# A change to a kernel

A Trainium2 kernel in raw Bass. Each change is traced through the code before it is run; then its result is given, and at the end why.

## The inputs

From the reference program:

~~~python
D_MODEL = 1024
BATCH = 1
SEQ = 1024
DEPTH = 1
N_MIXERS = 4
EPS = 1e-6
CONV_WIDTH = 31
HGRN_EXPAND = 128
HGRN_HEADS = D_MODEL // HGRN_EXPAND
HGRN_CHUNK = 64
POOL_WINDOWS = (2, 4, 8, 16)
POOL_GROUPS = len(POOL_WINDOWS)
POOL_DIM = D_MODEL // POOL_GROUPS
SB_HEADS = 16
SB_HEAD_DIM = D_MODEL // SB_HEADS
SB_BLOCK = 128
MOE_GROUPS = 4
MOE_EXPERTS_PER_GROUP = 8
MOE_EXPERTS = MOE_GROUPS * MOE_EXPERTS_PER_GROUP
MOE_TOP_K = 2
MOE_HIDDEN = D_MODEL // 2
MOE_BLOCK = 128
ATT_HEADS = 8
ATT_KV_HEADS = 2
ATT_HEAD_DIM = 128
ATT_GROUP = ATT_HEADS // ATT_KV_HEADS
ROPE_THETA = 500000.0
ROPE_FRACTION = 4
IDX_HEADS = 4
IDX_DIM = 64
TOPK_MAX = 256
Q_BLOCK = 128
SSM_EXPAND = 2
SSM_D_INNER = SSM_EXPAND * D_MODEL
SSM_HEAD_DIM = 64
SSM_HEADS = SSM_D_INNER // SSM_HEAD_DIM
SSM_GROUPS = 4
SSM_STATE = 128
SSM_CONV = 4
SSM_CHUNK = 128
N_BRANCHES = 2
ATT_Q_DIM = ATT_HEADS * ATT_HEAD_DIM
ATT_KV_DIM = ATT_KV_HEADS * ATT_HEAD_DIM
IDX_ROT_DIM = IDX_DIM // ROPE_FRACTION
def setup_inputs(seed=0):
    out = dict(first_inputs(seed))
    for name, value in second_inputs(seed + 1).items():
        if name != "x":
            out[name + "_2"] = value
    return out
def setup_inputs(seed=0):
    import zlib
    import numpy as np
    out = dict(_drawn_inputs(seed))
    spreads = {}
    factors = {'ada_b': 2.866,
     'norm_mix_g': 4.386,
     'norm_ffn_g': 2.873,
     'conv_b_in': 8.0,
     'conv_b_dw': 7.505,
     'conv_ln_g': 4.34,
     'conv_ln_b': 8.0,
     'moe_b_rg': 8.0,
     'moe_b_re': 8.0,
     'ada_b_2': 8.0,
     'q_norm_g_2': 8.0,
     'k_norm_g_2': 8.0,
     'idx_k_ln_g_2': 8.0,
     'idx_k_ln_b_2': 154.79,
     'conv_b_2': 8.0,
     'd_skip_2': 5.383,
     'ssm_norm_g_2': 3.398}
    for name, (base, spread) in spreads.items():
        noise = np.random.default_rng([zlib.crc32(name.encode()), seed]).standard_normal(out[name].shape)
        drawn = base * np.exp(spread * noise) if base else spread * noise
        out[name] = jnp.asarray(drawn.astype(out[name].dtype))
    for name, factor in factors.items():
        out[name] = (out[name] * factor).astype(out[name].dtype)
    return out
~~~

## The kernel

This version passes the check below. Parts that the changes do not touch are left out, as marked.

~~~python
import numpy as np
from contextlib import ExitStack
import concourse.bass as bass
from concourse import mybir
F32 = mybir.dt.float32
I32 = mybir.dt.int32
U32 = mybir.dt.uint32
BF16 = mybir.dt.bfloat16
F16 = mybir.dt.float16
ALU = mybir.AluOpType
ACT = mybir.ActivationFunctionType
AX = mybir.AxisListType
P = 128
D = 1024
S = 1024
KC = D // P
TT = S // P
HALF = 512
EPS = 1e-6
CONV = 31
GROUPS, PER_GROUP = 4, 8
EXPERTS = GROUPS * PER_GROUP
FFN = D // 2
ROUTE_ROWS = 2 * S // P + EXPERTS
BLOCK = P // 2
SLOT_BLOCKS = 2 * S // BLOCK + EXPERTS
TABLE_ROWS = SLOT_BLOCKS + 1
HEADS, KV_HEADS, HD = 8, 2, 128
IDX_HEADS, IDX_DIM = 4, 64
TOPK = 256
# ... lines 31 to 33 left out
GW = HPG * SSM_HD
# ... lines 35 to 40 left out
EARLY_GATES = 8
EARLY_Z = 2
W_UP = 256.0
# ... lines 44 to 61 left out
    freq = [np.power(500000.0, -(2.0 * np.arange(n // 2) / n)) for n in (HD // 4, IDX_DIM // 4)]
# ... lines 63 to 75 left out
        self.nc, self.ctx, self.ins, self.sems = nc, ctx, ins, []
    def sb(self, name, shape, dtype=F32, ctx=None):
        return (ctx or self.ctx).enter_context(self.nc.sbuf_tensor(name, shape, dtype))
    def ps(self, name, shape, dtype=F32, ctx=None):
        return (ctx or self.ctx).enter_context(self.nc.psum_tensor(name, shape, dtype))
    def sem(self, name):
        self.sems.append(self.nc.alloc_semaphore(name))
        return self.sems[-1]
# ... lines 84 to 89 left out
    def pv(self, name, i=0, n=1):
        at = PV_AT[name] + i
        return self.params[:, at:at + n]
def chain(eng, sem):
    count = [0]
    def step(ins):
        count[0] += 1
        ins.then_inc(sem, 1)
        eng.wait_ge(sem, count[0])
    return step
def product(nc, out, lhsT, rhs, start, stop):
    (lh, ll), (rh, rl) = lhsT, rhs
    nc.tensor.matmul(out, lhsT=lh, rhs=rh, start=start, stop=False)
    nc.tensor.matmul(out, lhsT=lh, rhs=rl, start=False, stop=False)
    return nc.tensor.matmul(out, lhsT=ll, rhs=rh, start=False, stop=stop)
def part(pair, *index):
    return tuple(pair[(slice(None), n, *index)] for n in range(2))
# ... lines 107 to 124 left out
def modulation_products(k, step, w, sums, j, rows=range(KC)):
    for c in rows:
        scale = k.csilu[:, int(j >= 6 * D // HALF), c:c + 1]
# ... lines 128 to 138 left out
        last = k.nc.tensor.matmul(out[:, col:col + 1], lhsT=sums[:, m * P:(m + 1) * P],
                                  rhs=k.const("ones")[:, 0:1], start=True, stop=True)
# ... lines 141 to 147 left out
    nc, ins = k.nc, k.ins
# ... lines 149 to 159 left out
        dve_step = k.sem("mod_dve_step")
# ... lines 161 to 266 left out
def high_part(nc, out, w):
    return nc.scalar.activation(out, w, ACT.Copy, scale=W_UP)
def low_part(nc, out, w, high):
    return nc.vector.scalar_tensor_tensor(out, in0=w, scalar=W_UP, in1=high, op0=ALU.mult, op1=ALU.subtract)
# ... lines 271 to 274 left out
    nc, ins = k.nc, k.ins
    with ExitStack() as ctx:
        w, w_in = k.cw, k.cw_in
        ada_slot = k.late_slot
        ws, high, low = k.cws, k.cws_high, k.cws_low
        b_up, b_ph = k.sb("cb_up", [P, KC], ctx=ctx), k.sb("cb_ph", [P, CG, KC], ctx=ctx)
        u, sig = k.sb("cu", [P, S], ctx=ctx), k.steps[:, :, :, :].rearrange("p n t h -> p (n t h)")[:, 0:S]
# ... lines 282 to 292 left out
        h_high, h_low = k.sem("c_h_high"), k.sem("c_h_low")
        ada_in, ada_used = k.sem("c_ada_in"), k.sem("c_ada_used")
        mm_done, sig_done, u_done, small, dve_step = (k.sem(f"c_{n}") for n in ("mm", "sig", "u", "small", "dve"))
        u_high, u_low, u_stored, y_out, y_stored = (k.sem(f"c_{n}") for n in (
            "u_high", "u_low", "u_stored", "y_out", "y_stored"))
        u_in, y_in = [k.sem(f"c_u_in{i}") for i in range(2)], [k.sem(f"c_y_in{i}") for i in range(2)]
        part_means, shift_sb, centred, squared, summed = (k.sem(f"c_{n}") for n in (
            "part_means", "shift_sb", "centred", "squared", "summed"))
# ... lines 301 to 305 left out
        last = KC - 1
# ... lines 307 to 432 left out
            def split(i):
                act.wait_ge(w_in[i % 2], 32 * (i // 2 + 1))
                if i >= 2:
                    act.wait_ge(mm_done, i - 1)
                high_part(nc, ws[:, 0, i % 2], w[:, i % 2]).then_inc(high, 1)
# ... lines 438 to 476 left out
            def split(i):
                dve.wait_ge(high, i + 1)
                low_part(nc, ws[:, 1, i % 2].rearrange("p a c q -> p (a c q)"),
                         w[:, i % 2].rearrange("p a c q -> p (a c q)"),
                         ws[:, 0, i % 2].rearrange("p a c q -> p (a c q)")).then_inc(low, 1)
# ... lines 482 to 557 left out
    nc, ins, w = k.nc, k.ins, k.next_w
# ... lines 559 to 562 left out
        sb = lambda n, s, d=F32: k.sb(f"f_{n}", s, d, ctx=ctx)
# ... lines 564 to 580 left out
        w_in = [k.sem(f"f_w_in{c}") for c in range(KC)]
        ada_in = [k.sem(f"f_ada_in{i}") for i in range(3)]
        (mean_done, mean_free, centred, squared, sq_used, var_sb, std_done, scaled, activated, h_high, h_low) = (
            k.sem(f"f_{n}") for n in ("mean_done", "mean_free", "centred", "squared", "sq_used", "var_sb", "std_done",
                                      "scaled", "activated", "h_high", "h_low"))
        (gain_ready, bias_mm, gate_mm, gate_sb, high, low, mm_done, gated_done, added) = (
            k.sem(f"f_{n}") for n in ("gain_ready", "bias_mm", "gate_mm", "gate_sb", "high", "low", "mm_done",
                                      "gated_done", "added"))
# ... lines 589 to 593 left out
        k.x_stored = nc.alloc_semaphore("x_stored")
        block = ctx.enter_context(nc.Block())
        y = lambda h, c: k.y[:, c, h * HALF:(h + 1) * HALF]
        hT = lambda n, h, c: k.hT[:, n, c, h * HALF:(h + 1) * HALF]
# ... lines 598 to 923 left out
            def normalise(t):
                act.wait_ge(row_rstd, t + 1)
                if t == 0:
                    act.wait_ge(low, KC)
                    act.wait_ge(ada_used, 2)
                if t >= 4:
                    act.wait_ge(k.normed_stored[t % 4], 16 * (t // 4))
                    act.wait_ge(turned, 2 * (t - 3))
                nc.scalar.activation(normed[:, t % 4, :].rearrange("p (c q) -> p q c", c=KC),
                                     k.x_tok[:, t, :].rearrange("p (q c) -> p q c", c=KC), ACT.Copy, scale=ss[:, t:t + 1]) \
                    .then_inc(normed_ready, 1)
                act.wait_ge(normed_ready, t + 1)
                act.dma_start(k.normed_dram[t * P:(t + 1) * P, :], normed[:, t % 4, :]).then_inc(k.normed_stored[t % 4], 16)
# ... lines 937 to 1004 left out
def router_stage(k):
    nc, ins = k.nc, k.ins
    NL = GROUPS + EXPERTS
    with ExitStack() as ctx:
        sb = lambda n, s, d=F32: k.sb(f"r_{n}", s, d, ctx=ctx)
# ... lines 1010 to 1015 left out
        c1, m1, m2, e2, gp = (sb(n, [P, TT]) for n in ("c1", "m1", "m2", "e2", "gp"))
        cnt, nb, cum, start, one = (sb(n, [P, EXPERTS]) for n in ("cnt", "nb", "cum", "start", "one"))
        dfull = sb("dfull", [P, TT, EXPERTS])
        dest_f, blk, low = sb("dest_f", [P, 2, TT]), sb("blk", [P, 2, TT]), sb("low", [P, 2, TT])
# ... lines 1020 to 1027 left out
        mask_ready, pos_done, hot, tab_done, tables16, dve_step = (k.sem(f"r_{n}") for n in (
            "mask_ready", "pos_done", "hot", "tab_done", "tables16", "dve_step"))
        desc_g, desc_e = rows[:, 0:GROUPS], rows[:, GROUPS:NL]
# ... lines 1031 to 1036 stand in the diff
            load_down(k, sp, 2)
# ... lines 1038 to 1141 left out
            nc.gpsimd.tensor_copy(before16[:, :], k.const("before")).then_inc(tables16, 1)
            nc.gpsimd.tensor_copy(ones16[:, :], k.const("ones")).then_inc(tables16, 1)
WEIGHT_SLOTS = 3
UNIT = KC * FFN
# ... lines 1146 to 1157 left out
def alloc_expert_weights(k):
# ... lines 1159 to 1162 left out
    k.g_in, k.u_in, k.d_in = ([k.nc.alloc_semaphore(f"m_{n}_in{i}") for i in range(WEIGHT_SLOTS)] for n in ("g", "u", "d"))
# ... lines 1164 to 1172 left out
def experts_stage(k):
# ... lines 1174 to 1176 left out
    with ExitStack() as ctx:
        sb = lambda n, s, d=F32: k.sb(f"m_{n}", s, d, ctx=ctx)
# ... lines 1179 to 1186 left out
        x_in, idx_ready, xt_done, xt_sb, gu_done, sg_done, hid_done, ht_done, ht_sb, y_done, y_read, y_stored = (
# ... lines 1188 to 1193 stand in the diff
        def end(eng, e):
            return eng.value_load(k.block_end[0:1, e:e + 1], min_val=e + 1, max_val=SLOT_BLOCKS)
# ... lines 1196 to 1248 left out
        def _(pe):
# ... lines 1250 to 1288 left out
            for e in range(EXPERTS):
                behind = end(pe, e)
                pe.wait_ge(k.g_in[e % WEIGHT_SLOTS], 16 * (e // WEIGHT_SLOTS + 1))
# ... lines 1292 to 1298 left out
                first = behind
# ... lines 1300 to 1305 stand in the diff
                    nc.scalar.activation(sg[:, i, :], gu_ps[i][g_rows, 0:FFN // 2], ACT.Silu).then_inc(sg_done, 1)
# ... lines 1307 to 1310 left out
                act.wait_ge(y_read, n + 2)
# ... lines 1312 to 1322 stand in the diff
                dve.wait_ge(xt_done, n + 1)
                for c in range(KC):
# ... lines 1325 to 1330 stand in the diff
                for i in range(2):
# ... lines 1332 to 1336 left out
                dve.wait_ge(y_stored, 32 * n + 32)
                nc.vector.tensor_tensor(y[:, :], y_ps[:, :], k.gate_half[:, :], ALU.mult).then_inc(y_read, 1)
def alloc_routing(k, ctx):
    k.dest = k.sb("dest", [P, 2, TT], U32, ctx=ctx)
    k.row_gain, k.row_gain_in, k.row_gain_out = (k.sb("row_gain", [P, 2, KC], ctx=ctx), k.nc.alloc_semaphore("row_gain_in"),
                                                 k.nc.alloc_semaphore("row_gain_out"))
# ... lines 1343 to 1346 left out
    k.block_end = k.sb("block_end", [P, EXPERTS], I32, ctx=ctx)
# ... lines 1348 to 1361 left out
ROPE_A, ROPE_I = HD // 4 // 2, IDX_DIM // 4 // 2
# ... lines 1363 to 1370 left out
def tokens_stage(k):
    nc, ins = k.nc, k.ins
    with ExitStack() as ctx:
        sb = lambda n, s, d=F32: k.sb(f"q_{n}", s, d, ctx=ctx)
# ... lines 1375 to 1378 left out
        final = cells(k, rest_at + KC * rest, D)
# ... lines 1380 to 1384 left out
        full = cells(k, 3 * S, S).rearrange("p (c q) -> p c q", c=KC)
        row0, row1 = sb("row0", [P, 2, D]), sb("row1", [P, D])
        stat, rstd = sb("stat", [P, 2, 2]), sb("rstd", [P, 2, 2])
        sums = sb("sums", [P, 2, 2])
# ... lines 1389 to 1399 stand in the diff
            .rearrange("p (a b d) -> p a b d", a=2, b=2)
# ... lines 1401 to 1415 stand in the diff
        gain, shift = k.gain[:, 2 * KC:3 * KC], k.mod[:, 6 * KC:7 * KC]
        bank_of = lambda n: (n // 4 + 2) % 4
# ... lines 1418 to 1425 stand in the diff
            sp.dma_start(lnr[:, 0, :], ins["idx_ln_g"].partition_broadcast(P)).then_inc(small_in, 16)
            sp.dma_start(lnr[:, 1, :], ins["idx_ln_b"].partition_broadcast(P)).then_inc(small_in, 16)
# ... lines 1428 to 1433 stand in the diff
        def _(pe):
            def turn(t):
# ... lines 1436 to 1438 left out
                if t >= 4:
                    pe.wait_ge(tr_out, 4 * (t - 3))
# ... lines 1441 to 1444 left out
            def transposes(t):
                pe.wait_ge(ready, t + 1)
                if t:
                    pe.wait_ge(tr_out, 4 * t)
# ... lines 1449 to 1470 left out
            for c in range(KC):
                pe.wait_ge(high, c + 1)
# ... lines 1473 to 1478 left out
            for t in range(1, TT):
                tile_in(t)
                for n in range(4):
                    if n == 3 and t + 2 < TT:
                        turn(t + 2)
                    pe.wait_ge(raw_done, 5 * (t - 1) + evac[n])
# ... lines 1485 to 1490 stand in the diff
            def split(c):
                act.wait_ge(k.tok_in[c], 16)
                w = token_weights(k, c)
                high_part(nc, w_q[:, 0, c, :], w[:, 0:S])
                high_part(nc, w_rest[:, 0, c, :], w[:, S:TOKEN_COLS]).then_inc(high, 1)
            def squares(t):
                act.wait_ge(summed, t + 1)
                nc.scalar.activation(row1[:, :], k.x_tok[:, t, :], ACT.Square,
                                     accum_out=sums[:, t % 2, 0:1]).then_inc(x_squared, 1)
            def weighed_squares(t):
                act.wait_ge(weighed, t + 1)
                act.wait_ge(x_squared, t + 1)
                nc.scalar.activation(row1[:, :], row0[:, t % 2], ACT.Square,
                                     accum_out=sums[:, t % 2, 1:2]).then_inc(w_squared, 1)
            def roots(t):
                act.wait_ge(var2, t + 1)
                nc.scalar.activation(stat[:, t % 2], stat[:, t % 2], ACT.Sqrt).then_inc(std2, 1)
            def residual(t):
                act.wait_ge(normed, t + 1)
                nc.scalar.activation(row0[:, t % 2], row0[:, t % 2], ACT.Copy,
                                     scale=rstd[:, t % 2, 0:1]).then_inc(second, 1)
# ... lines 1512 to 1523 left out
            def evacuate(t, n):
                a, b = spans[n]
                act.wait_ge(mm_done, 4 * t + n + 1)
                if n == 2:
                    nc.scalar.activation(raw[:, t % 2, a:a + 256], mm[n][:, 0:256], ACT.Copy,
                                         scale=1.0 / W_UP).then_inc(raw_done, 1)
                    nc.scalar.activation(k.v_tok[:, t, :], mm[n][:, 256:512], ACT.Copy,
                                         scale=1.0 / W_UP).then_inc(raw_done, 1)
                    return
                at = a if n < 2 else a - V_COLS
                nc.scalar.activation(raw[:, t % 2, at:at + b - a], mm[n][:, 0:b - a], ACT.Copy,
                                     scale=1.0 / W_UP).then_inc(raw_done, 1)
            def out(t):
                span = slice(t * P, (t + 1) * P)
                for n in range(4):
                    act.wait_ge(tr_done, 4 * t + n + 1)
# ... lines 1540 to 1545 left out
                    else:
# ... lines 1547 to 1564 stand in the diff
            split(6)
            roots(1)
            residual(1)
            split(7)
            high_tokens(1)
            squares(2)
# ... lines 1571 to 1584 stand in the diff
                nc.scalar.activation(ss[:, t % 2], ss[:, t % 2], ACT.Sqrt).then_inc(std, 1)
                act.wait_ge(inverse, t + 1)
                for h in range(QK_HEADS):
# ... lines 1588 to 1603 stand in the diff
                if t >= 2:
                    pool.wait_ge(x_stored[t % 2], 16 * (t // 2))
                nc.gpsimd.indirect_dma_start(
                    out=row0[:, t % 2, :], out_offset=None, in_=k.slot_out,
                    in_offset=bass.IndirectOffsetOnAxis(ap=k.dest_nat[:, 0, t:t + 1], axis=0)).then_inc(row0_in[t % 2], 16)
            def fetch1(t):
                if t:
                    pool.wait_ge(w_squared, t)
                nc.gpsimd.indirect_dma_start(
                    out=row1[:, :], out_offset=None, in_=k.slot_out,
                    in_offset=bass.IndirectOffsetOnAxis(ap=k.dest_nat[:, 1, t:t + 1], axis=0)).then_inc(row1_in, 16)
            def weigh(t):
                pool.wait_ge(summed, t + 1)
# ... lines 1617 to 1624 stand in the diff
                qk = raw[:, t % 2, 0:QK_COLS]
                pool.wait_ge(raw_done, 5 * t + 3)
# ... lines 1627 to 1652 stand in the diff
            v = nc.vector
            def split(c):
                dve.wait_ge(high, c + 1)
                w = token_weights(k, c)
                low_part(nc, w_q[:, 1, c, :], w[:, 0:S], w_q[:, 0, c, :])
                low_part(nc, w_rest[:, 1, c, :], w[:, S:TOKEN_COLS], w_rest[:, 0, c, :]).then_inc(low, 1)
            def add_rows(t):
                x = k.x_tok[:, t, :]
                if t == 0:
                    dve.wait_ge(k.x_natural, 16)
                    dve.wait_ge(k.nat_in, 64)
                dve.wait_ge(row0_in[t % 2], 16 * (t // 2 + 1))
                step(v.scalar_tensor_tensor(x, in0=row0[:, t % 2], scalar=k.gates_nat[:, 0, t:t + 1], in1=x,
                                            op0=ALU.mult, op1=ALU.add))
# ... lines 1667 to 1672 stand in the diff
                step(v.tensor_scalar(stat[:, s], sums[:, s], 1.0 / D, None, ALU.mult))
                step(v.tensor_scalar(stat[:, s, 0:1], stat[:, s, 0:1], EPS, None, ALU.add))
                v.scalar_tensor_tensor(stat[:, s, 1:2], in0=stat[:, s, 0:1], scalar=EPS, in1=stat[:, s, 1:2],
                                       op0=ALU.mult, op1=ALU.add).then_inc(var2, 1)
            def normalise(t):
                s = t % 2
                dve.wait_ge(std2, t + 1)
# ... lines 1680 to 1706 stand in the diff
                x1, x2 = x[:, :, 0:half], x[:, :, half:2 * half]
# ... lines 1708 to 1710 left out
                v.tensor_tensor(c, x2, cs, ALU.mult)
# ... lines 1712 to 1725 stand in the diff
            normalise(1)
            split(5)
            split(6)
            split(7)
# ... lines 1730 to 1745 stand in the diff
                v.tensor_copy(k.dt_raw[:, t, :], r[:, QK_COLS + 324:QK_COLS + 356])
# ... lines 1747 to 1751 left out
                step(v.tensor_scalar(ss[:, s, 10:11], ss[:, s, 10:11], 1.0 / IDX_DIM, EPS, ALU.mult, ALU.add))
# ... lines 1753 to 1760 stand in the diff
# ... lines 1761 to 1763 left out
                rope(kc_[:, s].unsqueeze(1), 1, ROPE_I, ROPE_A, t)
                rope(qi, IDX_HEADS, ROPE_I, ROPE_A, t)
# ... lines 1766 to 1773 stand in the diff
                                           gq[:, n, :].unsqueeze(1).to_broadcast([P, b - a, HD]), ALU.mult)
                    step(last)
                rope(heads, QK_HEADS, ROPE_A, 0, t)
                dve.sem_inc(ready, 1)
# ... lines 1778 to 1780 left out
def select_stage(k):
    nc, ins = k.nc, k.ins
    first = TOPK // P
    with ExitStack() as ctx:
        sb = lambda n, s, d=F32: k.sb(f"s_{n}", s, d, ctx=ctx)
# ... lines 1786 to 1788 left out
        scaled = k.sem("s_scaled")
        high, low = k.sem("s_high"), k.sem("s_low")
        blocks = list(range(first, TT))
# ... lines 1792 to 1796 left out
        sig = [cells(k, 3 * S, S), sb("sig", [P, S])[:, :]]
        junk = [x.bitcast(BF16)[:, n * S:(n + 1) * S] for x in (ties, rank) for n in range(2)]
        found, cand, kept = (sb(n, [P, len(blocks)], I32) for n in ("found", "cand", "kept"))
        count, room = sb("count", [P, len(blocks)]), sb("room", [P, len(blocks)])
# ... lines 1801 to 1803 left out
# ... lines 1804 to 1812 stand in the diff
        share = [range(i - 1, i) if i else () for i in range(len(blocks) - 1)] + [range(len(blocks) - 2, n_jobs)]
        block = ctx.enter_context(nc.Block())
        @block.sync
        def _(sp):
# ... lines 1817 to 1829 stand in the diff
# ... lines 1830 to 1841 left out
            def job(j, a):
                if a == 0:
                    pe.wait_ge(high, j + 1)
# ... lines 1845 to 1861 left out
        def _(act):
            def split(j):
                act.wait_ge(w_in[j % 2], 16 * (j // 2 + 1))
                high_part(nc, w[:, j % 2], w[:, j % 2]).then_inc(scaled, 1)
                if j >= 2:
                    act.wait_ge(pj_done, j - 1)
                act.wait_ge(scaled, j + 1)
                nc.scalar.copy(ws[:, 0, j % 2], w[:, j % 2]).then_inc(high, 1)
            split(0)
            for i, b in enumerate(blocks):
                n, _ = causal(b)
                for h in range(IDX_HEADS):
# ... lines 1874 to 1879 left out
                    dst = work[:, work_at[i]:work_at[i + 1]] if h == 0 else rl[:, m % 2, 0:n]
                    nc.scalar.activation(dst, rl[:, m % 2, 0:n], ACT.Copy,
                                         scale=k.widx[:, b, h:h + 1]).then_inc(relu_sb, 1)
                for j in share[i]:
# ... lines 1884 to 1892 stand in the diff
                        act.wait_ge(*((part_low, n - 1) if n >= 2 else (used, len(blocks) * (IDX_HEADS - 1))))
                        nc.scalar.copy(k.parts[n][:, 0, :], k.whole[n]).then_inc(part_high, 1)
        @block.gpsimd
        def _(pool):
            nc.gpsimd.tensor_scalar(future[:, :], k.const("before"), -BIG, None, ALU.mult).then_inc(fut, 1)
            pool.wait_ge(fut, 1)
            def split(j):
                pool.wait_ge(high, j + 1)
                for c in range(0, KC, 2):
                    last = nc.gpsimd.tensor_tensor(ws[:, 1, j % 2, c:c + 2], w[:, j % 2, c:c + 2], ws[:, 0, j % 2, c:c + 2],
                                                   ALU.subtract)
                last.then_inc(low, 1)
# ... lines 1905 to 1974 left out
    ready = k.x_tok[:, 4, :].bitcast(F16).rearrange("p (b c q) -> p b c q", b=2, c=KC)
# ... lines 1976 to 1978 left out
    scale = float(HD ** -0.5)
    lag, shared, slots = 4, HEADS // KV_HEADS, 4
    with ExitStack() as ctx:
        sb = lambda n, s, d=F32: k.sb(f"a_{n}", s, d, ctx=ctx)
# ... lines 1983 to 1994 left out
        n_jobs = len(groups) * shared
# ... lines 1996 to 2000 left out
        w_raw, w_in, ready = branch_first(k)
# ... lines 2002 to 2129 left out
    nc, ins = k.nc, k.ins
# ... lines 2131 to 2140 left out
        g_in, late_used, late_mm = (k.sem(f"ba_{n}") for n in ("g_in", "late_used", "late_mm"))
        late_in = [k.sem(f"ba_late_in{n}") for n in range(2)]
        acc = [k.ps(f"ba_ps{i}", [P, S], ctx=ctx) for i in range(2)]
        w_in = [k.sem(f"ba_w_in{i}") for i in range(2)]
        done, out, high, low, o_high, o_low = (k.sem(f"ba_{n}") for n in ("done", "out", "high", "low", "o_high", "o_low"))
# ... lines 2146 to 2149 left out
        r_in, a_done, absx, exped, plus, logged, adt_ready, summed, expsum, dve_step = (k.sem(f"d_{n}") for n in (
            "r_in", "a_done", "absx", "exped", "plus", "logged", "adt_ready", "summed", "expsum", "dve_step"))
# ... lines 2152 to 2201 left out
            def split(j):
                act.wait_ge(w_in[j % 2], 16 * ((j + 1) // 2))
                if j >= 3:
                    act.wait_ge(done, j - 1)
                high_part(nc, ws[:, 0, j % 2], w[:, j % 2]).then_inc(high, 1)
# ... lines 2207 to 2249 left out
            def split(j):
                dve.wait_ge(high, j)
                low_part(nc, ws[:, 1, j % 2].rearrange("p c q -> p (c q)"), w[:, j % 2].rearrange("p c q -> p (c q)"),
                         ws[:, 0, j % 2].rearrange("p c q -> p (c q)")).then_inc(low, 1)
# ... lines 2254 to 2295 left out
    last = 8 * D + 16
# ... lines 2297 to 2316 left out
    nc, ins = k.nc, k.ins
# ... lines 2318 to 2320 left out
        sb = lambda n, s, d=F32: k.sb(f"i{g}_{n}", s, d, ctx=ctx)
# ... lines 2322 to 2328 left out
        w_in = [k.sem(f"i{g}_w_in{i}") for i in range(2)]
        pads, pj_done, u_done, conv, act_done, tr_done, tr_out, dve_step, high, low = (
            k.sem(f"i{g}_{n}") for n in ("pads", "pj_done", "u_done", "conv", "act_done", "tr_done",
                                        "tr_out", "dve_step", "high", "low"))
# ... lines 2333 to 2359 left out
                nc.gpsimd.tensor_copy(k.after16, k.const("after")).then_inc(parts, 1)
# ... lines 2361 to 2419 left out
            def split(j):
                dve.wait_ge(high, splits(j))
                low_part(nc, ws[j % 2][:, 1].rearrange("p c q -> p (c q)"), raw(j).rearrange("p c q -> p (c q)"),
                         ws[j % 2][:, 0].rearrange("p c q -> p (c q)")).then_inc(low, 1)
# ... lines 2424 to 2453 left out
            def split(j):
                if j:
                    act.wait_ge(w_in[j % 2], 16 * ((j + 1) // 2))
                elif g == 0:
                    act.wait_ge(first_in, 16)
                if j >= 2:
                    act.wait_ge(pj_done, j - 1)
                high_part(nc, ws[j % 2][:, 0], raw(j)).then_inc(high, 1)
# ... lines 2462 to 2502 left out
    nc, ins = k.nc, k.ins
    heads = slice(g * HPG, (g + 1) * HPG)
    with ExitStack() as ctx:
        sb = lambda n, s, d=F32: k.sb(f"y{g}_{n}", s, d, ctx=ctx)
# ... lines 2507 to 2526 left out
        before = lambda j: max((i for i in range(j) if bank_of[i] == bank_of[j]), default=None)
# ... lines 2528 to 2764 left out
    nc, ins = k.nc, k.ins
# ... lines 2766 to 2768 left out
        sig, att = k.mg_sig, k.mg_att
# ... lines 2770 to 2775 left out
        w_in = [k.sem(f"mg_w_in{c}") for c in range(KC)]
        x_in, stored, last_added = k.sem("mg_x_in"), k.sem("mg_stored"), k.sem("mg_last_added")
        cols = lambda h: slice(h * HALF, (h + 1) * HALF)
        high, low, mul, summed, m_high, m_low = (k.sem(f"mg_{n}") for n in (
            "high", "low", "mul", "summed", "m_high", "m_low"))
        gate_mm, gate_sb, mm_done, gated_done, added = (k.sem(f"mg_{n}") for n in (
            "gate_mm", "gate_sb", "mm", "gated_done", "added"))
# ... lines 2783 to 2853 left out
            def split(c):
                dve.wait_ge(high, c + 1)
                low_part(nc, ws[:, 1, c, :], weight(c), ws[:, 0, c, :]).then_inc(low, 1)
# ... lines 2857 to 2898 left out
def mixer_program(nc, ins, out):
    with ExitStack() as ctx:
# ... lines 2901 to 2915 left out
        with ExitStack() as first:
# ... lines 2917 to 2919 left out
            with ExitStack() as means:
# ... lines 2921 to 2939 left out
                route = ExitStack()
# ... lines 2941 to 2949 stand in the diff
            k.v_tok = cells(k, UNIT + 2 * S, 2 * S).rearrange("p (t d) -> p t d", t=TT)
            k.qidxT, k.kidxT = cells(k, 0, 2 * S).rearrange("p (a s) -> p a s", a=2), cells(k, 2 * S, S)
            k.qT = k.x_tok[:, :, :].rearrange("p t (h q) -> p t h q", q=P)
            spare = 2 * UNIT + sum(P * (b + 1) for b in range(TOPK // P, TT))
            k.whole = [k.x_tok[:, t, :] for t in range(TT)] + [k.kT[:, a, :] for a in range(KV_HEADS)] + \
                [k.v_tok[:, 4 * n:4 * n + 4, :].rearrange("p t d -> p (t d)") for n in range(2)]
# ... lines 2956 to 2961 stand in the diff
# ... lines 2962 to 2965 left out
def second_block(k, out):
    ctx = k.ctx
    k.clear_semaphores()
    with ExitStack() as s:
        k.y_ssm = k.sb("y_ssm", [P, KC, S], ctx=s)
        k.mg_sig, k.mg_att = (halves_of_hT(k, n).rearrange("p (a s) -> p a s", a=4) for n in range(2))
        k.mg_sig_in, k.mg_att_in = ([k.nc.alloc_semaphore(f"mg_{n}_in{i}") for i in range(4)] for n in ("sig", "att"))
        k.mg_first_in = k.nc.alloc_semaphore("mg_first_in")
# ... lines 2974 to 3031 left out
~~~

## The check

Each version is built for the chip and then run in the instruction-level simulator with its race detector on. The run must end, and the outputs must be finite and agree with the reference within bounds. A version can fail by a data race, a semaphore race, a deadlock, NaN or inf, wrong values, a read of memory that it has not written, or a refusal by the build. The simulator fills memory that was never written with NaN and refuses most reads of bytes that still belong to an earlier tile. The race detector takes semaphore waits and drains, with what follows from them, as order. Queue order serves between TensorE's matmuls and transposes, except in the row-tile case below; on another engine it does not order a compute instruction's write after an earlier compute instruction's read, whatever the distance. It also counts as data races, when nothing orders them, two engines on one PSUM bank and 32-partition quadrant, reads included; two matmuls from different row tiles of one tiling mode into one bank and quadrant; and two Pool instructions in which different Q7 cores both read or both write the same 16 partitions, the cores being counted from each operand's start partition. A wait on an engine's compute instruction covers its earlier compute instructions. Most reads of SBUF or PSUM bytes last written under another tensor's name are refused, padding included.

## Change 1, to the kernel above

~~~diff
--- before.py
+++ after.py
@@ -1031,6 +1031,8 @@
         block = ctx.enter_context(nc.Block())
         @block.sync
         def _(sp):
+            sp.dma_start(k.pos_i[:, :], ins["positions"]).then_inc(k.pos_in, 16)
+            sp.dma_start(k.freq[:, :], ins["freq"].partition_broadcast(P)).then_inc(k.pos_in, 16)
             for n in range(4):
                 sp.wait_ge(k.normed_stored[n], 16 * TT // 4)
             load_up(k, sp, 1)
@@ -1188,6 +1190,7 @@
             k.sem(f"m_{n}") for n in ("x_in", "idx_ready", "xt_done", "xt_sb", "gu_done", "sg_done", "hid_done",
                                       "ht_done", "ht_sb", "y_done", "y_read", "y_stored"))
         turn = k.sem("m_turn")
+        k.y_stored, k.turn = y_stored, turn
         order_out = k.sem("m_order_out")
         g_rows, u_rows = slice(BLOCK, P), slice(0, BLOCK)
         block = ctx.enter_context(nc.Block())
@@ -1300,6 +1303,9 @@
         @block.scalar
         def _(act):
             blocks = end(act, EXPERTS - 1)
+            act.wait_ge(k.ang_ready, 1)
+            nc.scalar.activation(k.sin[:, :, :], k.sin[:, :, :], ACT.Sin)
+            nc.scalar.activation(k.cos[:, :, :], k.cos[:, :, :], ACT.Sin)
             with act.Fori(0, blocks) as n:
                 for i in range(2):
                     act.wait_ge(gu_done, 4 * n + 2 * i + 2)
@@ -1312,11 +1318,10 @@
                 for half in range(2):
                     act.dma_start(k.slot_out[bass.ds(n * BLOCK, BLOCK), half * HALF:(half + 1) * HALF],
                                   y[half * BLOCK:(half + 1) * BLOCK, :]).then_inc(y_stored, 16)
-            act.wait_ge(y_stored, 32 * blocks + 32)
-            act.sem_inc(turn, 1)
         @block.vector
         def _(dve):
             blocks = end(dve, EXPERTS - 1)
+            step = chain(dve, k.sem("m_dve_step"))
             dve.sem_inc(y_read, 1)
             dve.sem_inc(y_stored, 32)
             def turned(n):
@@ -1325,6 +1330,29 @@
                     last = nc.vector.tensor_scalar(xT[:, c, :], xt_ps[:, c, :], gain[:, c:c + 1], shift[:, c:c + 1],
                                                    ALU.mult, ALU.add)
                 last.then_inc(xt_sb, 1)
+            def angles():
+                nf = ROPE_A + ROPE_I
+                dve.wait_ge(k.pos_in, 32)
+                step(nc.vector.tensor_copy(k.pos[:, :], k.pos_i[:, :]))
+                step(nc.vector.tensor_tensor(k.ang[:, :, :], k.pos[:, :].unsqueeze(2).to_broadcast([P, TT, nf]),
+                                     k.freq[:, :].unsqueeze(1).to_broadcast([P, TT, nf]), ALU.mult))
+                step(nc.vector.tensor_scalar(k.cos[:, :, :], k.ang[:, :, :], float(1 / (2 * np.pi)), None, ALU.mult))
+                step(nc.vector.tensor_scalar(k.cos[:, :, :], k.cos[:, :, :], 12582912.0, None, ALU.add))
+                step(nc.vector.tensor_scalar(k.cos[:, :, :], k.cos[:, :, :], -12582912.0, None, ALU.add))
+                c1 = 6.28125
+                c2 = float(np.float32(np.round((2 * np.pi - c1) * 2 ** 21) / 2 ** 21))
+                for part in (c1, c2, 2 * np.pi - c1 - c2):
+                    step(nc.vector.scalar_tensor_tensor(k.ang[:, :, :].rearrange("p t f -> p (t f)"),
+                                                in0=k.cos[:, :, :].rearrange("p t f -> p (t f)"), scalar=float(-part),
+                                                in1=k.ang[:, :, :].rearrange("p t f -> p (t f)"),
+                                                op0=ALU.mult, op1=ALU.add))
+                step(nc.vector.tensor_scalar(k.sin[:, :, :], k.ang[:, :, :], 3.1415925, -3.1415925, ALU.min, ALU.max))
+                step(nc.vector.scalar_tensor_tensor(k.cos[:, :, :].rearrange("p t f -> p (t f)"),
+                                            in0=k.sin[:, :, :].rearrange("p t f -> p (t f)"), scalar=-1.0,
+                                            in1=k.sin[:, :, :].rearrange("p t f -> p (t f)"), op0=ALU.mult, op1=ALU.max))
+                nc.vector.tensor_scalar(k.cos[:, :, :], k.cos[:, :, :], -1.0, float(np.pi / 2), ALU.mult, ALU.add) \
+                    .then_inc(k.ang_ready, 1)
+            angles()
             dve.wait_ge(k.row_gain_in, 32)
             turned(0)
             with dve.Fori(0, blocks) as n:
@@ -1389,11 +1417,7 @@
         sq = k.steps[:, :, :, :].rearrange("p n t h -> p (n t h)")
         gq = k.gate_half[:, 0:2 * HD].rearrange("p (a d) -> p a d", a=2)
         lnr = k.gate_half[:, 2 * HD:2 * HD + 2 * IDX_DIM].rearrange("p (a d) -> p a d", a=2)
-        pos_i, pos = sb("pos_i", [P, TT], I32), sb("pos", [P, TT])
-        nf = ROPE_A + ROPE_I
-        freq, ang = sb("freq", [P, nf]), sb("ang", [P, TT, nf])
-        sin, cos = sb("sin", [P, TT, nf]), sb("cos", [P, TT, nf])
-        turns = cos
+        sin, cos = k.sin, k.cos
         ss, mu = sb("ss", [P, 2, QK_HEADS + 1]), sb("mu", [P, 2])
         kc_, ksq = sb("kc", [P, 2, IDX_DIM]), sb("ksq", [P, IDX_DIM])
         kd = k.router_w[:, :, :].rearrange("p c n -> p (c n)")[:, 0:4 * IDX_DIM] \
@@ -1401,15 +1425,18 @@
         mm = [k.ps(f"q_mm{i}", [P, HALF], ctx=ctx) for i in range(4)]
         tp = k.ps("q_tp", [P, 4, HALF], ctx=ctx)
         high, low = k.sem("q_high"), k.sem("q_low")
-        pos_in, small_in, mm_done, raw_done, tr_done, tr_out = (k.sem(f"q_{n}") for n in (
-            "pos_in", "small_in", "mm_done", "raw_done", "tr_done", "tr_out"))
-        sq_done, var, std, scaled, inverse, ready, ang_ready, trig, dve_step = (k.sem(f"q_{n}") for n in (
-            "sq_done", "var", "std", "scaled", "inverse", "ready", "ang_ready", "trig", "dve_step"))
+        small_in, mm_done, raw_done, tr_done, tr_out = (k.sem(f"q_{n}") for n in (
+            "small_in", "mm_done", "raw_done", "tr_done", "tr_out"))
+        sq_done, var, std, scaled, inverse, ready, dve_step = (k.sem(f"q_{n}") for n in (
+            "sq_done", "var", "std", "scaled", "inverse", "ready", "dve_step"))
         row0_in, row1_in = [k.sem(f"q_row0_in{n}") for n in range(2)], k.sem("q_row1_in")
         final_in, summed, x_squared, weighed, w_squared = (k.sem(f"q_{n}") for n in (
             "final_in", "summed", "x_squared", "weighed", "w_squared"))
         var2, std2, rstd2, normed, second = (k.sem(f"q_{n}") for n in ("var2", "std2", "rstd2", "normed", "second"))
         x_stored = [k.sem(f"q_x_stored{n}") for n in range(2)]
+        g_in, g_high, g_low, g_done = (k.sem(f"q_gate_{n}") for n in ("in", "high", "low", "done"))
+        w_gate, ws_gate = row1[:, :].rearrange("p (c q) -> p c q", c=KC), \
+            row0[:, 0].bitcast(F16).rearrange("p (b c q) -> p b c q", b=2, c=KC)
         h_turned, h_full, h_high, h_low = (k.sem(f"q_h_{n}") for n in ("turned", "full", "high", "low"))
         spans = [(0, 512), (512, 1024), (1024, 1536), (1536, TOKEN_COLS)]
         evac = (1, 2, 4, 5)
@@ -1418,8 +1445,6 @@
         block = ctx.enter_context(nc.Block())
         @block.sync
         def _(sp):
-            sp.dma_start(pos_i[:, :], ins["positions"]).then_inc(pos_in, 16)
-            sp.dma_start(freq[:, :], ins["freq"].partition_broadcast(P)).then_inc(pos_in, 16)
             sp.dma_start(final, ins["final_g"].partition_broadcast(P)).then_inc(final_in, 16)
             sp.dma_start(gq[:, 0, :], ins["q_norm_g"].partition_broadcast(P)).then_inc(small_in, 16)
             sp.dma_start(gq[:, 1, :], ins["k_norm_g"].partition_broadcast(P)).then_inc(small_in, 16)
@@ -1428,6 +1453,8 @@
             for t in range(TT):
                 sp.wait_ge(second, t + 1)
                 sp.dma_start(k.x_dram[t * P:(t + 1) * P, :], row0[:, t % 2]).then_inc(x_stored[t % 2], 16)
+            sp.wait_ge(w_squared, TT)
+            sp.dma_start(w_gate, ins["w_gates"][0]).then_inc(g_in, 16)
             for n in range(2):
                 sp.wait_ge(x_stored[n], 16 * TT // 2)
         @block.tensor
@@ -1485,6 +1512,14 @@
                     for c in range(KC):
                         span_product(t, n, c)
                 transposes(t - 1)
+            pe.wait_ge(g_high, 1)
+            pe.wait_ge(g_low, 1)
+            pe.wait_ge(raw_done, 5 * (TT - 1) + 2)
+            for a in range(0, S, HALF):
+                for c in range(KC):
+                    last = product(nc, mm[a // HALF][:, :], part(ws_gate, c), part(k.hT, c, slice(a, a + HALF)),
+                                   c == 0, c == KC - 1)
+                last.then_inc(g_done, 1)
             transposes(TT - 1)
         @block.scalar
         def _(act):
@@ -1547,18 +1582,15 @@
                         last = nc.scalar.copy(k.kidxT[:, span], src[:, 0, :])
                     last.then_inc(tr_out, 1)
             split(0)
-            act.wait_ge(ang_ready, 1)
-            nc.scalar.activation(sin[:, :, :], sin[:, :, :], ACT.Sin)
-            nc.scalar.activation(cos[:, :, :], cos[:, :, :], ACT.Sin).then_inc(trig, 1)
             split(1)
             split(2)
             squares(0)
-            split(3)
             weighed_squares(0)
             roots(0)
-            residual(0)
+            split(3)
             split(4)
             high_tokens(0)
+            residual(0)
             split(5)
             squares(1)
             weighed_squares(1)
@@ -1571,14 +1603,18 @@
             weighed_squares(2)
             roots(2)
             residual(2)
+            squares(3)
+            weighed_squares(3)
+            roots(3)
+            residual(3)
             act.wait_ge(low, KC)
             for n in range(4):
                 evacuate(0, n)
             high_tokens(2)
             for t in range(TT):
-                if t + 3 < TT:
-                    squares(t + 3)
-                    weighed_squares(t + 3)
+                if t + 4 < TT:
+                    squares(t + 4)
+                    weighed_squares(t + 4)
                 if t:
                     out(t - 1)
                 act.wait_ge(var, t + 1)
@@ -1588,16 +1624,23 @@
                     x = raw[:, t % 2, h * HD:(h + 1) * HD]
                     last = nc.scalar.activation(x, x, ACT.Copy, scale=ss[:, t % 2, h:h + 1])
                 last.then_inc(scaled, 1)
-                if t + 3 < TT:
-                    roots(t + 3)
-                    residual(t + 3)
+                if t + 4 < TT:
+                    roots(t + 4)
+                    residual(t + 4)
                 if t + 1 < TT:
                     for n in range(3):
                         evacuate(t + 1, n)
                     if t + 3 < TT:
                         high_tokens(t + 3)
                     evacuate(t + 1, 3)
+                if t == TT - 3:
+                    act.wait_ge(g_in, 16)
+                    act.wait_ge(x_stored[0], 16 * TT // 2)
+                    high_part(nc, ws_gate[:, 0], w_gate).then_inc(g_high, 1)
             out(TT - 1)
+            act.wait_ge(g_done, 2)
+            for a in range(0, S, HALF):
+                nc.scalar.activation(k.z_att[:, 0, a:a + HALF], mm[a // HALF][:, :], ACT.Silu, scale=1.0 / W_UP)
         @block.gpsimd
         def _(pool):
             def fetch0(t):
@@ -1617,8 +1660,7 @@
                 nc.gpsimd.tensor_tensor(row0[:, t % 2], k.x_tok[:, t, :], final, ALU.mult).then_inc(weighed, 1)
             def low_tokens(t):
                 pool.wait_ge(h_high, t + 1)
-                if t == 0:
-                    pool.wait_ge(low, 4)
+                pool.wait_ge(h_low, t)
                 nc.gpsimd.tensor_tensor(k.hT[:, 1, :, t * P:(t + 1) * P], full, k.hT[:, 0, :, t * P:(t + 1) * P],
                                         ALU.subtract).then_inc(h_low, 1)
             def heads(t):
@@ -1627,26 +1669,32 @@
                 if t:
                     pool.wait_ge(var, t)
                 nc.gpsimd.tensor_tensor(sq[:, :], qk, qk, ALU.mult).then_inc(sq_done, 1)
+            blocks = pool.value_load(k.block_end[0:1, EXPERTS - 1:EXPERTS], min_val=EXPERTS, max_val=SLOT_BLOCKS)
             pool.wait_ge(k.nat_in, 64)
+            pool.wait_ge(k.y_stored, 32 * blocks + 32)
+            pool.sem_inc(k.turn, 1)
             fetch0(0)
             fetch1(0)
             fetch0(1)
             pool.wait_ge(final_in, 16)
-            for t in range(3):
-                weigh(t)
+            pool.wait_ge(weighed, 1)
+            for t in range(4):
+                if t:
+                    weigh(t)
                 fetch1(t + 1)
-                low_tokens(t)
+                if 0 < t < 3:
+                    low_tokens(t)
                 fetch0(t + 2)
             for t in range(TT):
-                if t + 3 < TT:
-                    weigh(t + 3)
                 if t + 4 < TT:
-                    fetch1(t + 4)
+                    weigh(t + 4)
+                if t + 5 < TT:
+                    fetch1(t + 5)
                 heads(t)
                 if t + 3 < TT:
                     low_tokens(t + 3)
-                if t + 5 < TT:
-                    fetch0(t + 5)
+                if t + 6 < TT:
+                    fetch0(t + 6)
         @block.vector
         def _(dve):
             step = chain(dve, dve_step)
@@ -1667,6 +1715,14 @@
                 dve.wait_ge(row1_in, 16 * (t + 1))
                 v.scalar_tensor_tensor(x, in0=row1[:, :], scalar=k.gates_nat[:, 1, t:t + 1], in1=x,
                                        op0=ALU.mult, op1=ALU.add).then_inc(summed, 1)
+            def first_weigh():
+                dve.wait_ge(summed, 1)
+                dve.wait_ge(final_in, 16)
+                v.tensor_tensor(row0[:, 0], k.x_tok[:, 0, :], final, ALU.mult).then_inc(weighed, 1)
+            def first_low():
+                dve.wait_ge(h_high, 1)
+                dve.wait_ge(low, 4)
+                v.tensor_tensor(k.hT[:, 1, :, 0:P], full, k.hT[:, 0, :, 0:P], ALU.subtract).then_inc(h_low, 1)
             def variances(t):
                 s = t % 2
                 dve.wait_ge(w_squared, t + 1)
@@ -1680,27 +1736,6 @@
                 v.reciprocal(rstd[:, s], stat[:, s]).then_inc(rstd2, 1)
                 dve.wait_ge(rstd2, t + 1)
                 v.tensor_scalar(k.x_tok[:, t, :], row0[:, s], rstd[:, s, 1:2], None, ALU.mult).then_inc(normed, 1)
-            def angles():
-                dve.wait_ge(pos_in, 32)
-                step(v.tensor_copy(pos[:, :], pos_i[:, :]))
-                step(v.tensor_tensor(ang[:, :, :], pos[:, :].unsqueeze(2).to_broadcast([P, TT, nf]),
-                                     freq[:, :].unsqueeze(1).to_broadcast([P, TT, nf]), ALU.mult))
-                step(v.tensor_scalar(turns[:, :, :], ang[:, :, :], float(1 / (2 * np.pi)), None, ALU.mult))
-                step(v.tensor_scalar(turns[:, :, :], turns[:, :, :], 12582912.0, None, ALU.add))
-                step(v.tensor_scalar(turns[:, :, :], turns[:, :, :], -12582912.0, None, ALU.add))
-                c1 = 6.28125
-                c2 = float(np.float32(np.round((2 * np.pi - c1) * 2 ** 21) / 2 ** 21))
-                for part in (c1, c2, 2 * np.pi - c1 - c2):
-                    step(v.scalar_tensor_tensor(ang[:, :, :].rearrange("p t f -> p (t f)"),
-                                                in0=turns[:, :, :].rearrange("p t f -> p (t f)"), scalar=float(-part),
-                                                in1=ang[:, :, :].rearrange("p t f -> p (t f)"),
-                                                op0=ALU.mult, op1=ALU.add))
-                step(v.tensor_scalar(sin[:, :, :], ang[:, :, :], 3.1415925, -3.1415925, ALU.min, ALU.max))
-                step(v.scalar_tensor_tensor(cos[:, :, :].rearrange("p t f -> p (t f)"),
-                                            in0=sin[:, :, :].rearrange("p t f -> p (t f)"), scalar=-1.0,
-                                            in1=sin[:, :, :].rearrange("p t f -> p (t f)"), op0=ALU.mult, op1=ALU.max))
-                v.tensor_scalar(cos[:, :, :], cos[:, :, :], -1.0, float(np.pi / 2), ALU.mult, ALU.add) \
-                    .then_inc(ang_ready, 1)
             def rope(x, heads, half, at, t):
                 cs = cos[:, t, at:at + half].unsqueeze(1).to_broadcast([P, heads, half])
                 sn = sin[:, t, at:at + half].unsqueeze(1).to_broadcast([P, heads, half])
@@ -1712,14 +1747,15 @@
                 step(v.tensor_tensor(d, x1, sn, ALU.mult))
                 v.tensor_tensor(x1, a, b, ALU.subtract)
                 step(v.tensor_tensor(x2, c, d, ALU.add))
-            angles()
             split(0)
+            split(1)
             add_rows(0)
-            split(1)
+            first_weigh()
             variances(0)
             normalise(0)
             split(2)
             split(3)
+            first_low()
             add_rows(1)
             split(4)
             variances(1)
@@ -1730,16 +1766,22 @@
             add_rows(2)
             variances(2)
             normalise(2)
+            add_rows(3)
+            variances(3)
+            normalise(3)
             dve.wait_ge(small_in, 64)
-            dve.wait_ge(trig, 1)
             for t in range(TT):
                 s = t % 2
                 r = raw[:, s, :]
                 heads = r[:, 0:QK_COLS].rearrange("p (h d) -> p h d", d=HD)
                 qi = r[:, QK_COLS:QK_COLS + 256].rearrange("p (h d) -> p h d", d=IDX_DIM)
                 ki = r[:, QK_COLS + 256:QK_COLS + 320]
-                if t + 3 < TT:
-                    add_rows(t + 3)
+                if t + 4 < TT:
+                    add_rows(t + 4)
+                if t == TT - 2:
+                    dve.wait_ge(g_high, 1)
+                    low_part(nc, ws_gate[:, 1].rearrange("p c q -> p (c q)"), w_gate.rearrange("p c q -> p (c q)"),
+                             ws_gate[:, 0].rearrange("p c q -> p (c q)")).then_inc(g_low, 1)
                 dve.wait_ge(raw_done, 5 * t + 5)
                 step(v.tensor_scalar(k.widx[:, t, :], r[:, QK_COLS + 320:QK_COLS + 324],
                                      float(IDX_HEADS ** -0.5 * IDX_DIM ** -0.5), None, ALU.mult))
@@ -1753,8 +1795,8 @@
                 dve.wait_ge(sq_done, t + 1)
                 step(v.tensor_reduce(ss[:, s, 0:10], sq[:, :].rearrange("p (h d) -> p h d", d=HD), AX.X, ALU.add))
                 v.tensor_scalar(ss[:, s, 0:10], ss[:, s, 0:10], 1.0 / HD, EPS, ALU.mult, ALU.add).then_inc(var, 1)
-                if t + 3 < TT:
-                    variances(t + 3)
+                if t + 4 < TT:
+                    variances(t + 4)
                 dve.wait_ge(std, t + 1)
                 v.reciprocal(ss[:, s], ss[:, s]).then_inc(inverse, 1)
                 dve.wait_ge(inverse, t + 1)
@@ -1766,8 +1808,8 @@
                 if t >= 2:
                     dve.wait_ge(tr_done, 4 * (t - 1))
                 step(v.tensor_copy(kd[:, s], kc_[:, s].unsqueeze(1).to_broadcast([P, 2, IDX_DIM])))
-                if t + 3 < TT:
-                    normalise(t + 3)
+                if t + 4 < TT:
+                    normalise(t + 4)
                 dve.wait_ge(scaled, t + 1)
                 for n, (a, b) in enumerate(((0, HEADS), (HEADS, QK_HEADS))):
                     last = v.tensor_tensor(heads[:, a:b, :], heads[:, a:b, :],
@@ -1804,9 +1846,9 @@
         w_in = [k.sem(f"s_w_in{i}") for i in range(2)]
         pj_done, pj_out, sc_done, relu, used, scored, counted, fut, dve_step = (k.sem(f"s_{n}") for n in (
             "pj_done", "pj_out", "sc_done", "relu", "used", "scored", "counted", "fut", "dve_step"))
-        n_jobs = 2 * KC + EARLY_GATES
+        n_jobs, early = 2 * KC + EARLY_GATES - 1, KC - 1
         stored, relu_sb = [k.sem(f"s_stored{n}") for n in range(2)], k.sem("s_relu_sb")
-        k.gates_stored, k.gates_stores = stored, 16 * (n_jobs - KC) // 2
+        k.gates_stored, k.gates_stores = stored, 16 * (n_jobs - early) // 2
         part_high, part_low = k.sem("s_part_high"), k.sem("s_part_low")
         first_part = len(blocks)
         groups = [range(0, 2), range(2, 6)]
@@ -1817,13 +1859,13 @@
             for j in range(n_jobs):
                 if j >= 2:
                     sp.wait_ge(low, j - 1)
-                sp.dma_start(w[:, j % 2], ins["w_gates"][j]).then_inc(w_in[j % 2], 16)
-                if j >= KC + 2:
+                sp.dma_start(w[:, j % 2], ins["w_gates"][j + 1]).then_inc(w_in[j % 2], 16)
+                if j >= early + 2:
                     sp.wait_ge(pj_out, j - 1)
-                    sp.dma_start(k.gates_dram[j - KC - 2], sig[j % 2]).then_inc(stored[j % 2], 16)
+                    sp.dma_start(k.gates_dram[j - early - 2], sig[j % 2]).then_inc(stored[j % 2], 16)
             for j in range(n_jobs, n_jobs + 2):
                 sp.wait_ge(pj_out, j - 1)
-                sp.dma_start(k.gates_dram[j - KC - 2], sig[j % 2]).then_inc(stored[j % 2], 16)
+                sp.dma_start(k.gates_dram[j - early - 2], sig[j % 2]).then_inc(stored[j % 2], 16)
         @block.tensor
         def _(pe):
             def scores(i, b, pair):
@@ -1884,9 +1926,9 @@
                     if j + 1 < n_jobs:
                         split(j + 1)
                     act.wait_ge(pj_done, j + 1)
-                    if j >= KC + 2:
-                        act.wait_ge(stored[j % 2], 16 * ((j - KC) // 2))
-                    dst, func = (k.z_att[:, j, :], ACT.Silu) if j < KC else (sig[j % 2], ACT.Sigmoid)
+                    if j >= early + 2:
+                        act.wait_ge(stored[j % 2], 16 * ((j - early) // 2))
+                    dst, func = (k.z_att[:, j + 1, :], ACT.Silu) if j < early else (sig[j % 2], ACT.Sigmoid)
                     nc.scalar.activation(dst, pj_ps[j % 2][:, :], func, scale=1.0 / W_UP).then_inc(pj_out, 1)
                     n = j - first_part
                     if 0 <= n < len(k.whole):
@@ -2941,9 +2983,16 @@
                 k.logits = k.sb("logits", [P, TT, GROUPS + EXPERTS], ctx=route)
                 front_stage(k)
             k.clear_semaphores()
+            nf = ROPE_A + ROPE_I
+            spare = k.steps[:, :, :, :].rearrange("p n t h -> p (n t h)")
+            by_tile = lambda x: x.rearrange("p (t f) -> p t f", t=TT)
+            k.ang, k.freq, k.pos = by_tile(spare[:, 0:TT * nf]), spare[:, TT * nf:(TT + 1) * nf], spare[:, HALF:HALF + TT]
+            k.pos_i = spare[:, HALF + TT:HALF + 2 * TT].bitcast(I32)
+            k.sin = by_tile(k.pv("conv_w_dw", 0, TT * nf))
+            k.cos = by_tile(k.logits[:, :, :].rearrange("p t n -> p (t n)")[:, 0:TT * nf])
+            k.pos_in, k.ang_ready = nc.alloc_semaphore("pos_in"), nc.alloc_semaphore("ang_ready")
             k.nat_in, k.tok_in = k.sem("nat_in"), [k.sem(f"tok_in{c}") for c in range(KC)]
             router_stage(k)
-            route.close()
             experts_stage(k)
             k.z_att = arena_units(k, 4, 2).rearrange("p (c s) -> p c s", c=KC)
             k.kT = cells(k, UNIT, 2 * S).rearrange("p (a s) -> p a s", a=KV_HEADS)
@@ -2956,6 +3005,7 @@
             k.parts = [x.bitcast(F16).rearrange("p (a n) -> p a n", a=2)
                        for x in [cells(k, spare + n * S, S) for n in range(2)] + k.whole[:-2]]
             tokens_stage(k)
+            route.close()
             k.clear_semaphores()
             with ExitStack() as att:
                 k.bias = k.sb("bias", [P, TT * (TT + 1) // 2 * P], BF16, ctx=att)
~~~

### Trace

1. The hunks in order.
- Router sync: two DMAs into `k.pos_i` and `k.freq`, `k.pos_in` +16 each.
- Experts: exports `k.y_stored` and `k.turn`. ACT gains a wait on `k.ang_ready` and two `Sin`, and loses the final `y_stored` wait and `turn` increment. DVE gains `m_dve_step` and `angles()`.
- Tokens allocations: `pos_i`, `pos`, `freq`, `ang`, `sin`, `cos` go; `q_gate_*` semaphores and views of `row1` and `row0[:, 0]` come.
- Tokens sync: position DMAs move out, gate weight load comes in. PE: gate products into `mm[0]`, `mm[1]`.
- Tokens ACT: `trig` gone, `residual(0)` later, tile 3's squares, roots and residual before the loop, lag 3 becomes 4, then the gate split and Silu.
- Tokens Pool: the `y_stored` wait, tile 0's `weigh` and `low_tokens` removed, first loop of four trips, later lags of `weigh`, `fetch1` and `fetch0` up one.
- Tokens DVE: `first_weigh`, `first_low`, tile 3 before the loop, lag 4, gate low part.
- Select: one job fewer, `early = 7`, weight index `j + 1`.
- Program: views on `k.steps`, `conv_w_dw` and `logits`; `route.close()` later.

2. The moved angle storage. `nf` = 16 + 8 = 24, so `TT * nf` = 192. `k.ang` takes columns 0:192 of `k.steps`, `k.freq` 192:216, `k.pos` 512:520, `k.pos_i` 520:528; these are disjoint, and `k.steps` has at least 1024 columns, since the conv stage slices `[:, 0:S]`. `k.cos` takes 192 of the 288 columns of `logits`, which `route.close()` now keeps alive. `k.sin` sits in `conv_w_dw`; its table width is not printed (eight chunks of 31 taps would be 248). Whether router or experts code uses `k.steps` in left-out lines cannot be settled. The later `spare = 2 * UNIT + ...` is reassigned before `k.parts` reads it.

3. Is `sin` ordered before `rope` without `trig`? ACT runs the two `Sin` after `act.wait_ge(k.ang_ready, 1)`. DVE's `rope` comes after `dve.wait_ge(raw_done, 5 * t + 5)`, an increment by later ACT compute instructions, and a wait on an engine's compute instruction covers its earlier compute instructions. So `raw_done` closes it. Sin inputs are clamped to ±3.1415925, and `cos` receives π/2 − |angle|.

4. The last expert stores. DVE's last trip waits only for `32 * blocks`, which leaves the final pair in flight. Pool now has `pool.wait_ge(k.y_stored, 32 * blocks + 32)` ahead of `fetch0(0)`, so the gathers from `k.slot_out` are covered. Whether something in the experts block waits on `turn`, and whether the tile `y` underlies a tokens tile written before Pool's wait, stands in left-out lines.

5. Two incrementers of one semaphore. `weighed`: DVE gives the first, Pool the rest. Could `weigh(1)` supply the first count? `pool.wait_ge(weighed, 1)` stands before the loop, so no. `h_low`: `low_tokens(t)` has `pool.wait_ge(h_low, t)`, so Pool's first increment follows DVE's `first_low`.

6. Coverage of Pool's loops. `weigh`: 1, 2, 3, then 4 to 7. `fetch1`: 0, then 1 to 4, then 5 to 7. `fetch0`: 0, 1, then 2 to 5, then 6, 7. `low_tokens`: 1, 2, then 3 to 7. Every tile is served exactly once, so the remaining question is whether the order agrees with ACT's.

7. First trips. DVE: `split(0)`, `split(1)`, `add_rows(0)` gives `summed` = 1, `first_weigh` gives `weighed` = 1. ACT's `squares(0)` and `weighed_squares(0)` give `w_squared` = 1, then `variances(0)`, `roots(0)`, `normalise(0)`. DVE's `split(3)` needs ACT's `split(3)`, which precedes `high_tokens(0)`; `first_low` needs `h_high` 1 and `low` 4, both reached. Pool t = 0: `fetch1(1)` needs `w_squared` 1; `fetch0(2)` needs `x_stored[0]` 16 from `residual(0)`. No cycle for tile 0.

8. Trip t = 1 of Pool: `weigh(1)` after `summed` 2 brings `weighed` to 2. `fetch1(2)` needs `w_squared` 2. `low_tokens(1)` needs `h_high` 2. ACT runs `weighed_squares(1)`, `split(6)`, `roots(1)`, `residual(1)`, `split(7)`, `high_tokens(1)`, so it gets there. `fetch0(3)` needs `x_stored[1]` 16, from `residual(1)`. This trip passes.

9. Trip t = 2 of Pool: `weigh(2)` brings `weighed` to 3; `fetch1(3)` waits for `w_squared` 3, which ACT's `weighed_squares(2)` supplies. Then `low_tokens(2)`, since `0 < t < 3`, executes `pool.wait_ge(h_high, t + 1)`, that is `h_high >= 3`. Where is the third high part? ACT calls `high_tokens(2)` only after the new `squares(3)`, `weighed_squares(3)`, `roots(3)`, `residual(3)`, after `act.wait_ge(low, KC)` and the four `evacuate(0, n)`.

10. What does ACT need on the way? `squares(3)` waits for `summed` 4: `add_rows(3)` on DVE has `row0_in[1]` 32 from `fetch0(3)` and `row1_in` 64 from `fetch1(3)`, both issued before Pool's block, so it passes. `weighed_squares(3)` then has `act.wait_ge(weighed, t + 1)`, that is `weighed >= 4`. The increments so far are `first_weigh`, `weigh(1)` and `weigh(2)`: three. The fourth is `weigh(3)`, in Pool's trip t = 3, behind `low_tokens(2)` on the same queue.

11. Closing the cycle: ACT at `weighed_squares(3)` waits for Pool's `weigh(3)`; Pool at `low_tokens(2)` waits for ACT's `high_tokens(2)`. Could another instruction raise `h_high` to 3? The body of `high_tokens` is left out, but it is called once per tile, and Pool's wait of `t + 1` is its printed order before reading `hT[:, 0]` of tile t, so the third count belongs to tile 2. In the passing code `high_tokens(2)` came before `squares(3)`, and `weigh(3)` stood in the second loop, so no cycle existed. The Trainium skill's PSUM page calls the ScalarE and GpSimd queues strict FIFO, so neither engine can pass its blocked instruction.

12. Remaining places. The gate load waits for `w_squared` 8; `high_part` at t = 5 waits for `x_stored[0]` 64, after `residual(7)` at t = 3; `ws_gate` fills 2·8·128 halves of the 1024 words. PE waits for `raw_done` 37, which covers the evacuations of `mm[0]` and `mm[1]` for tile 7. Select has 23 jobs and 16 stores, eight per slot. None of these shows a fault.

13. Weighing: the unseen users of `turn` and `y` stay open. The cycle between `weighed >= 4` and `h_high >= 3` is present on every schedule, before any output. The forecast is a deadlock in the tokens stage.

Verdict before the run: it deadlocks (chance of passing: 4 in 100).

### Result

The version deadlocked.

~~~text
DeadlockException: Deadlock detected!
simulate(): machine quiescent with 45 timeline(s) still parked — deadlock:
  core 0 I-10001: parked on SemWait { wait: SyncWait { sync_type: semaphore, id: 189, ant_name: Some("q_h_high"), wait_mode: sem_ge_imm, wait_value: Some(3), wait_reg: None }, receive_overhead_ns: 8 }
  core 0 I-10168: parked on SemWait { wait: SyncWait { sync_type: semaphore, id: 166, ant_name: Some("q_w_squared"), wait_mode: sem_ge_imm, wait_value: Some(4), wait_reg: None }, receive_overhead_ns: 7 }
  core 0 I-8391: parked on SemWait { wait: SyncWait { sync_type: semaphore, id: 171, ant_name: Some("q_second"), wait_mode: sem_ge_imm, wait_value: Some(4), wait_reg: None }, receive_overhead_ns: 0 }
  core 0 I-8552: parked on SemWait { wait: SyncWait { sync_type: semaphore, id: 149, ant_name: Some("q_raw_done"), wait_mode: sem_ge_imm, wait_value: Some(1), wait_reg: None }, receive_overhead_ns: 29 }
[cut]
~~~

## Trying a fix

Steps 9 to 11 found it: `q_h_high` 3 is Pool in `low_tokens(2)`, `q_w_squared` 4 is DVE in `variances(3)`, `q_second` 4 the tile 3 store on sync, `q_raw_done` 1 PE awaiting `evacuate(0, 0)`. Pool must run `weigh(3)` before `low_tokens(2)`.

~~~diff
--- before.py
+++ after.py
@@ -1683,7 +1683,8 @@
                     weigh(t)
                 fetch1(t + 1)
-                if 0 < t < 3:
+                if t == 1:
                     low_tokens(t)
                 fetch0(t + 2)
+            low_tokens(2)
             for t in range(TT):
                 if t + 4 < TT:
~~~

`weigh(3)`, `fetch1(4)` and `fetch0(5)` need only `summed` 4, `w_squared` 4 and `x_stored[1]` 32, all reachable before `high_tokens(2)`. `low_tokens(2)` still precedes `low_tokens(3)`, so the `h_low` counts keep their order. In the second loop `weigh(t + 4)` precedes `low_tokens(t + 3)`, so that cycle does not recur. The risk lies in faults after the deadlock: the gate views, `k.z_att`, and the selection counts. Those recounted hold, which favours a pass. Chance of passing: 82 in 100.

The patched version passed the check.

The run confirms that the new Pool order removes the cycle; the patched version was not run on a chip. It cures the fault and adds no wait. It gives up starting `low_tokens(2)` ahead of `fetch0(4)`, `weigh(3)`, `fetch1(4)` and `fetch0(5)`. The cause says "Pool must run `weigh(3)` before `low_tokens(2)`", but ACT calling `high_tokens(2)` ahead of `weighed_squares(3)` could also break the cycle, if left-out lines allow it.

## Why change 1 failed

A wait can be met only if its increment is not queued behind another wait that needs it. The rule comes from the code's waits and from the Trainium skill's PSUM page, which makes ScalarE and GpSimd queues strict FIFO. Its hang page lists unsatisfiable semaphore waits as a cause of hangs, so a chip would hang too (not run).

Before the change `high_tokens(2)` preceded `squares(3)` on ACT, which protected Pool's order.

The trace in hindsight. The forecast was right. Steps 9 to 11 decided it, and the message agrees with step 11's reading of the left-out body of `high_tokens`. ACT's park is not in the printed part of the message. Steps 2 and 4 left open other users of `k.steps`, `turn` and the experts tile `y`. The failing run does not fully settle them. The patched version, which alters only Pool's order, passes with the same storage and waits, so the check met no fault there. That pass settles nothing about the chip.

To carry over. When a change deepens a software pipeline's prologue by one tile, list each engine's waits in queue order, those of the earlier tiles included, and check that no increment that the new tile needs is queued behind a wait that can be met only after the new tile's own wait has passed.
